# A change to a kernel

A Trainium2 kernel in raw Bass. Each change is traced through the code before it is run; then its result is given, and at the end why.

## The inputs

From the reference program:

~~~python
D_MODEL = 1024
BATCH = 1
SEQ = 1024
DEPTH = 1
DEC_BATCH = 8
DEC_SEQ = 8
PAST_LEN = 1024
PAGE_SIZE = 128
DIL_GROUPS = ((128, 1), (512, 4), (2048, 16))
N_GROUPS = 3
N_SLOTS = 8
HEAD_DIM = 64
ATT_W = N_GROUPS * N_SLOTS * HEAD_DIM
ATT_OUT = N_SLOTS * HEAD_DIM
ROPE_THETA = 10000.0
BAND_BLOCK = 128
D_CONV = D_MODEL
CONV_WIDTH = 3
PEER_HEADS = 8
PEER_N_KEYS = 128
PEER_N_EXPERTS = PEER_N_KEYS * PEER_N_KEYS
PEER_D_KEY = 256
PEER_TOPK = 16
PEER_CHUNK = 128
LN_EPS = 1e-5
DEEPNORM_ALPHA = (2.0 * DEPTH) ** 0.25
DEEPNORM_BETA = (8.0 * DEPTH) ** -0.25
N_IN = 3 * ATT_W + 3 * D_CONV + 2 * D_MODEL
NEG_INF = -1e30
kernel_name = "dilated_conv_peer_hybrid_step"
~~~

The reference program's inputs, by name, type and shape:

~~~text
x_prompt: float32 [1, 1024, 1024]
x_sample: float32 [8, 8, 1024]
cache_kv_w128: float32 [1, 8, 128, 2, 8, 64]
cache_kv_w512: float32 [1, 8, 512, 2, 8, 64]
cache_kv_w2048: float32 [1, 8, 1024, 2, 8, 64]
state_conv: float32 [1, 8, 2, 1024]
w_in: float32 [1, 1024, 9728]
conv_w: float32 [1, 3, 1024]
w_branch_attn: float32 [1, 512, 1024]
w_branch_conv: float32 [1, 1024, 1024]
w_out: float32 [1, 1024, 1024]
ln1_g: float32 [1, 1024]
ln1_b: float32 [1, 1024]
peer_w_q: float32 [1, 1024, 2048]
peer_keys_1: float32 [1, 128, 128]
peer_keys_2: float32 [1, 128, 128]
peer_u: float32 [1, 16384, 1024]
peer_v: float32 [1, 16384, 1024]
ln2_g: float32 [1, 1024]
ln2_b: float32 [1, 1024]
~~~

## The kernel

This version passes the check below. Parts that the changes do not touch are left out, as marked.

~~~python
import math
from contextlib import ExitStack
from dataclasses import dataclass
import numpy as np
import concourse.bass as bass
from concourse import mybir
from concourse.alu_op_type import AluOpType as ALU
ACT = mybir.ActivationFunctionType
F32 = mybir.dt.float32
F32R = mybir.dt.float32r
BF16 = mybir.dt.bfloat16
U32 = mybir.dt.uint32
AX = mybir.AxisListType
P = 128
D = 1024
KD = D // P
# ... lines 17 to 19 left out
T = SEQ + NS
NT = (T + P - 1) // P
PT = SEQ // P
SLOTS, HD, NG = 8, 64, 3
AW = SLOTS * HD
ATT_W = NG * AW
SP = SLOTS // 2
# ... lines 27 to 31 left out
HEADS, KEYS, TOPK = 8, 128, 16
# ... lines 33 to 36 left out
TA = GTILES * P
TB = T - TA
NST = 2 * DB
CS = NST + 3
# ... lines 41 to 55 left out
LATE = Half("B", GTILES, NT - GTILES, TA, TB, ((0, TB // 2), (TB // 2, TB // 2)), SEQ - TA)
# ... lines 57 to 62 left out
def split3(pe, out, lh, ll, rh, rl, first, last):
    pe.matmul(out, lh, rh, start=first, stop=False)
    pe.matmul(out, lh, rl, start=False, stop=False)
    return pe.matmul(out, ll, rh, start=False, stop=last)
def prompt_attn(nc, io, k):
    W3 = NG * P
    NC = 4
# ... lines 70 to 73 left out
    NU = len(units)
# ... lines 75 to 93 left out
    with ExitStack() as c:
        def sb(n, s, d=F32):
            return c.enter_context(nc.sbuf_tensor(n, s, d))
        def sem(n):
            return nc.alloc_semaphore(n)
# ... lines 99 to 104 left out
        tmp = sb("rope_tmp", [P, 2, W3])
# ... lines 106 to 109 left out
        with nc.sbuf_tensor("w_parts_k", [P, 2, KD, W3], F32R) as w2:
# ... lines 111 to 115 left out
        ps = c.enter_context(nc.psum_tensor("a_ps", [P, 8, 512], F32))
# ... lines 117 to 154 left out
        def _(sp):
# ... lines 156 to 166 left out
            def keep_rows(s, which, buf):
                for g in range(NG):
                    first = (SEQ - min(GROUPS[g][0], SEQ)) // P
                    cols = slice(g * P, (g + 1) * P)
# ... lines 171 to 252 left out
                st = mine[:, 0, where, h] if kind == "N" else mine[:, 1, r_tile(where), h]
# ... lines 254 to 339 left out
                st = mine[:, 0, where, h] if kind == "N" else mine[:, 1, r_tile(where), h]
# ... lines 341 to 347 left out
                dst = O[:, 0, where] if kind == "N" else O[:, 1, r_tile(where)]
# ... lines 349 to 439 left out
                q = where if kind == "N" else r_tile(where)
# ... lines 441 to 585 left out
def conv_gates(nc, io, k, half, y0, rows):
    UNITS = (0, 2, 1, 3, 4)
    NU, NC, N = len(UNITS), len(half.chunks), half.n
# ... lines 589 to 592 left out
    with ExitStack() as c:
        def sb(n, s, d=F32):
            return c.enter_context(nc.sbuf_tensor(n + half.name, s, d))
        def sem(n):
            return nc.alloc_semaphore(n + half.name)
# ... lines 598 to 605 left out
        ps = c.enter_context(nc.psum_tensor("c_ps" + half.name, [P, 8, 512], F32))
# ... lines 607 to 787 left out
def branches(nc, io, k, half, y0, rows):
    KW = SP + KD
    NC, N = len(half.chunks), half.n
    at_row = spread(y0, rows, [1] * KD)
    with ExitStack() as c:
        def sb(n, s, d=F32):
            return c.enter_context(nc.sbuf_tensor(n + half.name, s, d))
        def sem(n):
            return nc.alloc_semaphore(n + half.name)
# ... lines 797 to 804 left out
        ps = c.enter_context(nc.psum_tensor("r_ps" + half.name, [P, 8, 512], F32))
# ... lines 806 to 810 left out
        cols = slice(half.lo, half.lo + N)
# ... lines 812 to 899 left out
class Norm:
    def __init__(self, nc, c, name, gain, bias, affine):
        def sb(n, s):
            return c.enter_context(nc.sbuf_tensor(f"{name}_{n}", s, F32))
        def sem(n):
            return nc.alloc_semaphore(f"{name}_{n}")
# ... lines 906 to 919 left out
    def stats(self, dve, x, n, update):
        y = self.y[:n, x]
        dve.scalar_tensor_tensor(out=y, in0=self.res[:n, x], scalar=ALPHA, in1=update, op0=ALU.mult,
                                 op1=ALU.add).then_inc(self.summed, 1)
# ... lines 924 to 933 left out
    def scale(self, dve, t, x, n):
# ... lines 935 to 937 left out
        dve.scalar_tensor_tensor(out=self.y[:n, x], in0=self.y[:n, x], scalar=self.rstd[:n, x:x + 1], in1=self.bias[:n],
                                 op0=ALU.mult, op1=ALU.add).then_inc(self.ready, 1)
def mix_ln1(nc, io, k, half, y0, rows):
    TL = half.tiles
    at_row = spread(y0, rows, [1] * TL)
    with ExitStack() as c:
        def sb(n, s, d=F32):
            return c.enter_context(nc.sbuf_tensor(n + half.name, s, d))
        def sem(n):
            return nc.alloc_semaphore(n + half.name)
# ... lines 948 to 963 left out
        N = Norm(nc, c, "n1" + half.name, io["ln1_g"], io["ln1_b"], affine)
        ml = sb("m_l", [P, 2, KD, P], F32R)
        ps = c.enter_context(nc.psum_tensor("m_ps" + half.name, [P, 2, 2, D], F32))
# ... lines 967 to 974 left out
        hh, hl = k["h" + half.name + "h"], k["h" + half.name + "l"]
# ... lines 976 to 983 left out
        def _(sp):
            def load_residual(i):
                if i >= 2:
                    sp.wait_ge(N.summed, i - 1)
                sp.dma_start(N.res[:n_of(i), i % 2], x_rows(i)).then_inc(res_in[i % 2], 16)
# ... lines 989 to 992 left out
        def _(act):
# ... lines 994 to 1001 left out
            for kk in range(KD):
                act.wait_ge(wraw_in[kk], 16 * (1 if half is EARLY else 2))
                act.activation(wh[:, kk], wraw[:, kk], ACT.Copy).then_inc(w_hi, 1)
            act.wait_ge(N.eps_ready, 1)
            def turned(i):
                n = n_of(i)
                act.wait_ge(h_turned, i + 1)
                act.activation(hh[:, :, i * P:i * P + n], ps[:, 1, i % 2].rearrange("p (j n) -> p j n", j=KD)[:, :, :n],
                               ACT.Copy).then_inc(ht_hi, 1)
# ... lines 1011 to 1019 left out
        def _(dve):
            N.start(dve)
            def split(i):
                x, n = i % 2, n_of(i)
                dve.wait_ge(m_hi, i + 1)
                for part in range(2):
                    rng = slice(part * KD // 2, (part + 1) * KD // 2)
# ... lines 1027 to 1029 left out
            for kk in range(KD):
                dve.wait_ge(w_hi, kk + 1)
                dve.tensor_tensor(wl[:, kk], wraw[:, kk], wh[:, kk].bitcast(F32), ALU.subtract).then_inc(w_lo, 1)
            def turned(i):
                n = n_of(i)
                cols = slice(i * P, i * P + n)
                dve.wait_ge(ht_hi, i + 1)
                dve.tensor_tensor(hl[:, :, cols], ps[:, 1, i % 2].rearrange("p (j n) -> p j n", j=KD)[:, :, :n],
                                  hh[:, :, cols].bitcast(F32), ALU.subtract).then_inc(ht_lo, 1)
            for i in range(TL):
# ... lines 1040 to 1049 left out
                if i == 0:
                    dve.wait_ge(N.consts, 32)
# ... lines 1052 to 1057 left out
        def _(pool):
            for i in range(TL):
                x, n = i % 2, n_of(i)
                at = (half.first + i) * P
                pool.wait_ge(N.ready, i + 1)
                pool.dma_start(io["s_h"][at:at + n], N.y[:n, x]).then_inc(h_out[x], 16)
# ... lines 1064 to 1068 left out
        def _(pe):
            def turn(i):
                x, n = i % 2, n_of(i)
                pe.wait_ge(N.ready, i + 1)
# ... lines 1073 to 1077 left out
            for i in range(TL):
                x, n = i % 2, n_of(i)
                pe.wait_ge(m_lo, i + 1)
                if i >= 2:
                    pe.wait_ge(N.summed, i - 1)
                for a in range(2):
                    for kk in range(KD):
                        if i == a == 0:
                            pe.wait_ge(w_lo, kk + 1)
# ... lines 1087 to 1093 left out
def retrieve_early(nc, io, k):
    half = EARLY
    K = TOPK
    TL, N = half.tiles, half.n
# ... lines 1098 to 1107 left out
    with ExitStack() as c:
        def sb(n, s, d=F32):
            return c.enter_context(nc.sbuf_tensor(n, s, d))
        def sem(n):
            return nc.alloc_semaphore(n)
# ... lines 1113 to 1129 left out
        hot = sb("q_hotA", [P, 2, TL, K, K])
# ... lines 1131 to 1134 left out
        ex, tot, rtot = sb("exA", [P, 2, TL, K]), sb("totA", [P, TL]), sb("rtotA", [P, TL])
        count, one, tick = sb("count16A", [P, K]), sb("oneA", [P, 1]), sb("q_tickA", [P, 1])
        sel, eidf = sb("selA", [P, 3, TL, P]), sb("eid_fA", [P, TL, P])
# ... lines 1138 to 1141 left out
        hh, hl = k["hAh"], k["hAl"]
        ps = c.enter_context(nc.psum_tensor("q_psA", [P, 8, 512], F32))
# ... lines 1144 to 1203 left out
        def _(act):
            def split_w(h, x):
# ... lines 1206 to 1210 left out
                act.activation(wh[:, x], raw[:, x], ACT.Copy).then_inc(w_hi, 1)
            def query(h, x):
# ... lines 1213 to 1218 left out
                act.activation(qh[:, x], ps[:, QB_AT], ACT.Copy).then_inc(q_hi, 1)
            def scores(h):
                if h >= 2:
                    act.wait_ge(topped, h - 1)
                for x in range(2):
                    act.wait_ge(s_ready, 2 * h + x + 1)
                    act.activation(s1[:, h % 2, x], ps[:, SC_AT].rearrange("p (t n) -> p t n", n=P),
                                   ACT.Copy).then_inc(s_copied, 1)
            def weights(h):
                act.wait_ge(e_ready, h + 1)
                act.activation(ex[:, h % 2], ex[:, h % 2], ACT.Exp).then_inc(e_done, 1)
            def one_hot(h, x):
# ... lines 1231 to 1233 left out
                act.activation(hot[:, x], hot[:, x], ACT.Relu, bias=one[:], scale=-1.0).then_inc(hot_ready, 1)
            def copy_queries(b):
# ... lines 1236 to 1239 left out
                for h in range(2):
                    rng = slice(h * HD, (h + 1) * HD)
# ... lines 1242 to 1244 left out
                act.activation(KT[:, :, P:P + NEW], st[:, 1], ACT.Copy).then_inc(st_done, 1)
# ... lines 1246 to 1250 left out
            def copy_probs(b):
# ... lines 1252 to 1256 left out
                act.activation(PTs[:NEW, CT], ps[:NEW, 5, P:2 * P], ACT.Copy).then_inc(pt_done, 1)
            def copy_out(b):
# ... lines 1259 to 1262 left out
                act.activation(O[:], ps[:, 5, 2 * P:3 * P], ACT.Copy, scale=rden[:]).then_inc(o_copied, 1)
            def keep(b):
                act.wait_ge(o_turned, b + 1)
                for h in range(2):
                    rng = slice(h * HD, (h + 1) * HD)
# ... lines 1268 to 1273 left out
            act.activation(kh[:], ps[:, SC_AT, :2 * P].rearrange("p (x n) -> p x n", x=2), ACT.Copy).then_inc(keys_hi, 1)
# ... lines 1275 to 1304 left out
        def _(pool):
            def split_w(h, x):
# ... lines 1307 to 1309 left out
                pool.tensor_tensor(wl[:, x], raw[:, x], wh[:, x].bitcast(F32), ALU.subtract).then_inc(w_lo, 1)
            def query(h, x):
                pool.wait_ge(q_hi, 2 * h + x + 1)
                pool.tensor_tensor(ql[:, x], qf[:], qh[:, x].bitcast(F32), ALU.subtract).then_inc(q_lo, 1)
            def distances(h):
# ... lines 1315 to 1317 left out
                for x in range(2):
                    pool.tensor_tensor(hot[:, x], hlf[:, h % 2, x].unsqueeze(3).to_broadcast([P, TL, K, K]),
                                       count[:].unsqueeze(1).unsqueeze(1).to_broadcast([P, TL, K, K]),
                                       ALU.subtract).then_inc(dist_ready, 1)
            def look_up(h, x):
# ... lines 1323 to 1326 left out
                pool.tensor_tensor(hot[:, x, :, :, :K // 2], hot[:, x, :, :, :K // 2], hot[:, x, :, :, K // 2:],
                                   ALU.add).then_inc(looked_up, 1)
# ... lines 1329 to 1346 left out
        def _(dve):
# ... lines 1348 to 1350 left out
            dve.tensor_tensor(kl[:], ps[:, SC_AT, :2 * P].rearrange("p (x n) -> p x n", x=2), kh[:].bitcast(F32),
                              ALU.subtract).then_inc(keys_lo, 1)
# ... lines 1353 to 1367 left out
            def pairs(h):
# ... lines 1369 to 1378 left out
                dve.tensor_tensor(ex[:, p], sc[:], sc[:, :, 0:1].to_broadcast([P, TL, K]), ALU.subtract).then_inc(e_ready, 1)
# ... lines 1380 to 1390 left out
                dve.tensor_tensor(hlf[:, p, 1], posf[:, 0], first[:], ALU.subtract).then_inc(pos_ready, 1)
# ... lines 1392 to 1439 left out
        def _(pe):
# ... lines 1441 to 1448 left out
            def key_scores(h):
                for x in range(2):
# ... lines 1451 to 1455 left out
                    for t in range(TL):
                        cols = slice(t * P, (t + 1) * P)
# ... lines 1458 to 1491 left out
            def weigh_values(b):
# ... lines 1493 to 1496 left out
                for j in range(CT + 1):
                    for s in range(SP):
                        cols = slice(s * P, (s + 1) * P)
                        w, x = (PTs, V[:, j, cols]) if j < CT else (PTs[:NEW], new[:, 2, cols])
# ... lines 1501 to 1515 left out
            for i in range(HEADS + 1):
                if i < HEADS:
# ... lines 1518 to 1526 left out
                    turn(i + 1)
                if i < HEADS:
# ... lines 1529 to 1534 stand in the diff
    TL, N = half.tiles, half.n
    FULL = half.prompt // P
    NU = 2 * HEADS
    with ExitStack() as c:
        def sb(n, s, d=F32):
            return c.enter_context(nc.sbuf_tensor(n + half.name, s, d))
        def sem(n):
            return nc.alloc_semaphore(n + half.name)
# ... lines 1543 to 1546 left out
        qf = sb("q_full", [P, N])
        qh, ql = sb("q_h", [P, 2, N], F32R), sb("q_l", [P, 2, N], F32R)
# ... lines 1549 to 1554 left out
        hot = sb("q_hot", [P, 2, TL, K, K])
        sc = sb("best", [P, TL, K])
        pos, posf = sb("best_pos", [P, 3, TL, K], U32), sb("best_pos_f", [P, 3, TL, K])
        first = sb("row_first", [P, TL, K])
        hlf = sb("pos_parts_f", [P, 2, 2, TL, K])
        ex, tot, rtot = sb("ex", [P, 2, TL, K]), sb("tot", [P, TL]), sb("rtot", [P, TL])
# ... lines 1561 to 1567 stand in the diff
        w_hi, w_lo = sem("q_w_hi"), sem("q_w_lo")
        q_ready = sem("q_ready")
        q_hi, q_lo = sem("q_hi"), sem("q_lo")
        s_ready = sem("q_s_ready")
        s_copied = sem("q_s_copied")
        topped = sem("topped")
        e_ready, e_done = sem("e_ready"), sem("e_done")
        hot_free = sem("q_hot_free")
# ... lines 1576 to 1586 stand in the diff
            for i in (HEADS - 2, HEADS - 1):
                query(i, i % 2, i < HEADS - 1)
                choose(i - 2, i % 2)
            choose(HEADS - 2, 0)
            choose(HEADS - 1, 1)
        w_view = io["peer_w_q"][0].rearrange("(k p) (h x c) -> x h p k c", p=P, x=2, c=P)
        @block.sync
        def _(sp):
# ... lines 1595 to 1604 stand in the diff
            act.sem_inc(q_hi, NC)
            act.wait_ge(keys_turned, 1)
            act.activation(kh[:], ps[:, 7, :2 * P].rearrange("p (x n) -> p x n", x=2), ACT.Copy).then_inc(keys_hi, 1)
# ... lines 1608 to 1613 stand in the diff
                        act.wait_ge(q_ready, h * (2 * NC) + (x * NC + y + 1 + 2 * NC))
                        act.wait_ge(s_ready, h * 2 + (x + 1))
                        act.wait_ge(q_lo, h * (2 * NC) + (x * NC + y + 1))
                        act.activation(qf[:, a:a + w], ps[:, y, :w], ACT.Copy)
# ... lines 1618 to 1623 stand in the diff
                    act.activation(s1[:NS, p, x, FULL], ps[:NS, 4, :P], ACT.Copy).then_inc(s_copied, 1)
            def exp(h, p):
                act.wait_ge(e_ready, h + 1)
                act.activation(ex[:, p], ex[:, p], ACT.Exp).then_inc(e_done, 1)
            def one_hot(h):
                for x in range(2):
                    act.wait_ge(dist_ready, h * 2 + (x + 1))
                    act.activation(hot[:, x], hot[:, x], ACT.Square)
                    act.drain()
                    act.activation(hot[:, x], hot[:, x], ACT.Relu, bias=one[:], scale=-1.0).then_inc(hot_ready, 1)
            act.wait_ge(one_ready, 1)
            for x in range(2):
                split_w(0, x)
# ... lines 1637 to 1642 stand in the diff
            pool.sem_inc(w_lo, 2)
            pool.sem_inc(q_lo, NC)
            pool.memset(one[:], 1.0).then_inc(one_ready, 1)
            def split_w(h, x):
                pool.wait_ge(w_hi, h * 2 + (x + 1))
                pool.tensor_tensor(wl[:, x], raw[:, x], wh[:, x].bitcast(F32), ALU.subtract).then_inc(w_lo, 1)
            def queries(h, more=True):
                for x in range(2):
                    for y, (a, w) in enumerate(half.chunks):
                        pool.wait_ge(q_hi, h * (2 * NC) + (x * NC + y + 1 + NC))
                        pool.tensor_tensor(ql[:, x, a:a + w], qf[:, a:a + w], qh[:, x, a:a + w].bitcast(F32),
# ... lines 1654 to 1659 stand in the diff
                for x in range(2):
                    pool.tensor_tensor(hot[:, x], hlf[:, p, x].unsqueeze(3).to_broadcast([P, TL, K, K]),
                                       count[:].unsqueeze(1).unsqueeze(1).to_broadcast([P, TL, K, K]),
                                       ALU.subtract).then_inc(dist_ready, 1)
                for x in range(2):
                    pool.wait_ge(hot_ready, h * 2 + (x + 1))
                    pool.tensor_tensor(hot[:, x], hot[:, x], ixf[:, p, x].unsqueeze(2).to_broadcast([P, TL, K, K]),
                                       ALU.mult)
                    pool.drain()
                    pool.tensor_tensor(hot[:, x, :, :, :K // 2], hot[:, x, :, :, :K // 2], hot[:, x, :, :, K // 2:],
                                       ALU.add).then_inc(looked_up, 1)
# ... lines 1671 to 1681 left out
        def _(dve):
# ... lines 1683 to 1687 left out
            dve.tensor_tensor(kl[:], ps[:, 7, :2 * P].rearrange("p (x n) -> p x n", x=2), kh[:].bitcast(F32),
                              ALU.subtract).then_inc(keys_lo, 1)
# ... lines 1690 to 1700 left out
            def top(h, p):
# ... lines 1702 to 1706 left out
                for row, rows, cols, at in ((0, A, K, 0), (A, K - A, B, A * K)):
                    m = dve.tensor_tensor(cand[:, :, at:at + rows * cols].rearrange("p t (a b) -> p t a b", b=cols),
                                          v[:, 0, :, row:row + rows].unsqueeze(3).to_broadcast([P, TL, rows, cols]),
                                          v[:, 1, :, :cols].unsqueeze(2).to_broadcast([P, TL, rows, cols]), ALU.add)
# ... lines 1711 to 1715 left out
                dve.tensor_tensor(ex[:, p], sc[:], sc[:, :, 0:1].to_broadcast([P, TL, K]), ALU.subtract).then_inc(e_ready, 1)
# ... lines 1717 to 1721 left out
                dve.scalar_tensor_tensor(hlf[:, p, 0], posf[:, 2], float(A * K // B - A), posf[:, 1], ALU.subtract, ALU.max)
                dve.drain()
                dve.tensor_scalar(first[:], hlf[:, p, 0], float(B), float(A * K - A * B), ALU.mult, ALU.add)
# ... lines 1725 to 1727 left out
                dve.tensor_tensor(hlf[:, p, 1], posf[:, 0], first[:], ALU.subtract).then_inc(pos_ready, 1)
            def finish(h, p):
                dve.wait_ge(e_done, h + 1)
                dve.tensor_reduce(tot[:], ex[:, p], AX.X, ALU.add)
# ... lines 1732 to 1749 stand in the diff
            top(HEADS - 1, 1)
            finish(HEADS - 2, 0)
            for y in range(y0 + first_rows, y0 + first_rows + last_rows):
                row_step(dve, k, y)
            finish(HEADS - 1, 1)
        @block.tensor
        def _(pe):
            pe.sem_inc(q_ready, 2 * NC)
            pe.sem_inc(s_ready, 2)
            pe.wait_ge(consts, 48)
            for x in range(2):
# ... lines 1761 to 1767 stand in the diff
                        pe.wait_ge(q_hi, h * (2 * NC) + (x * NC + y + 1))
                        for kk in range(KD):
# ... lines 1770 to 1775 stand in the diff
                        n = rows_of(half.first + t)
# ... lines 1777 to 1782 stand in the diff
    NB = TB // GB
    NTB = LATE.tiles
    NGR = GB // GT
    RB = 4
    with ExitStack() as c:
        def sb(n, s, d=F32):
            return c.enter_context(nc.sbuf_tensor(n, s, d))
        def sem(n):
            return nc.alloc_semaphore(n)
        sel = k["sel"]
        selT = sb("selT", [P, 3, TB])
        count = sb("count", [P, P])
        hot = sb("hot", [P, RB, 2, GT, P])
        blk = sb("gate_block", [P, 2, P, GB])
        ps = c.enter_context(nc.psum_tensor("g_ps", [P, 8, 512], F32))
# ... lines 1798 to 1807 left out
        def _(sp):
            sp.dma_start(count[:], io["c_count"]).then_inc(count_in, 16)
            for e in range(2):
                sp.dma_start(k["u_raw"][:, e], io["peer_uT"][e]).then_inc(k["u_in"][e], 16)
# ... lines 1812 to 1817 left out
        def _(act):
            for y in range(NTB):
                n = rows_of(LATE.first + y)
                act.wait_ge(t_ready, y + 1)
                act.activation(selT[:, :, y * P:y * P + n], ps[:, 4 + y % 2, :3 * P].rearrange("p (w n) -> p w n", w=3)[:, :, :n],
                               ACT.Copy).then_inc(t_done, 1)
            act.wait_ge(count_in, 16)
            act.activation(ps[:, 6, :P], count[:], ACT.Copy).then_inc(count_ready, 1)
            def copy(i):
# ... lines 1827 to 1830 left out
                act.activation(blk[:, 1 - b % 2, :, at * GT:(at + 1) * GT].rearrange("p i t -> p t i"),
                               ps[:, i % RB].rearrange("p (t i) -> p t i", t=GT), ACT.Copy).then_inc(g_done, 1)
# ... lines 1833 to 1853 left out
        def _(pe):
            for y in range(NTB):
# ... lines 1856 to 1858 left out
                for w in range(3):
                    m = pe.transpose(ps[:, 4 + y % 2, w * P:w * P + n], sel[:n, w, y], k["ident"][:n, :n])
                m.then_inc(t_ready, 1)
            for i in range(NGRP):
# ... lines 1863 to 1865 left out
                for y in range(GT):
                    m = pe.matmul(ps[:, i % RB, y * P:(y + 1) * P], hot[:, i % RB, 0, y], hot[:, i % RB, 1, y],
                                  start=True, stop=True)
                m.then_inc(g_ready, 1)
def experts(nc, io, k, y0):
    GE = 8
    NGE = KEYS // GE
    NSL = 2 * KD
    NPAIR = KEYS // 2
    NB = TB // GB
    CW = TB // 2
    CS = GE + 2
    VR, VS = 4, 3
    at_row = spread(y0, NSTEP - y0, ([5] * GE + [3] * NSL) * NGE)
    with ExitStack() as c:
        def sb(n, s, d=F32):
            return c.enter_context(nc.sbuf_tensor(n, s, d))
        def sem(n):
            return nc.alloc_semaphore(n)
        sb("u_place", [P, 2, D])
        uraw, vraw = k["u_raw"], sb("v_raw", [P, VR, 4 * P])
        uh, ul = sb("u_h", [P, 2, D], F32R), sb("u_l", [P, 2, D], F32R)
        vh, vl = sb("v_h", [P, VS, 4 * P], F32R), sb("v_l", [P, VS, 4 * P], F32R)
        ch, cl = sb("coef_h", [P, CS, TB], F32R), sb("coef_l", [P, CS, TB], F32R)
        gate = sb("x_gate", [P, 2, NB, 2, GB])
# ... lines 1891 to 1897 stand in the diff
        a_ready = sem("a_ready")
        gelu_done = sem("gelu_done")
        c_full, c_hi, c_done = sem("c_full"), sem("c_hi"), sem("c_done")
# ... lines 1901 to 1903 left out
        u_view, v_view = io["peer_uT"], io["peer_vQ"]
        g_view = io["s_g"].rearrange("i p b n -> i p (b n)")
# ... lines 1906 to 1916 stand in the diff
                if p >= 2:
                    sp.wait_ge(c_full, 2 * p - 2)
# ... lines 1919 to 1941 left out
            for g in range(-1, NGE):
# ... lines 1943 to 1945 left out
                        move_tiles(slot)
                        slot += 1
# ... lines 1948 to 1953 stand in the diff
                        move_tiles(slot)
                        slot += 1
            sp.wait_ge(k["f_out"], 16 * GTILES)
# ... lines 1957 to 1973 stand in the diff
                if e >= CS:
                    act.wait_ge(o_ready, NSL * ((e - CS) // GE + 1))
                act.activation(ch[:, e % CS], tmp[:, e % 2], ACT.Copy).then_inc(c_hi, 1)
            def split_v(n):
# ... lines 1978 to 1982 left out
                act.activation(vh[:, n % VS], vraw[:, n % VR], ACT.Copy).then_inc(v_hi, 1)
# ... lines 1984 to 1991 left out
            for g in range(-1, NGE):
# ... lines 1993 to 1998 left out
                for j in range(GE):
                    e = GE * g + GE + 2 + j
                    if e <= KEYS:
# ... lines 2002 to 2004 left out
                    if e < KEYS:
# ... lines 2006 to 2012 left out
            for r in range(y0 + RING, NSTEP):
                fetch_rows(pool, k, io, r)
# ... lines 2015 to 2024 stand in the diff
                dve.wait_ge(v_hi, n + 1)
                dve.tensor_tensor(vl[:, n % VS], vraw[:, n % VR], vh[:, n % VS].bitcast(F32), ALU.subtract).then_inc(v_lo, 1)
            def coefs(e):
# ... lines 2028 to 2034 stand in the diff
                dve.wait_ge(c_hi, e + 1)
                dve.tensor_tensor(cl[:, e % CS], tmp[:, e % 2], ch[:, e % CS].bitcast(F32), ALU.subtract).then_inc(c_done, 1)
            def add(g, d):
                n = g * KD + d
                out = acc[:, d].rearrange("p (y n) -> p y n", y=2)
                new = ps[:, 4 + 2 * (n % 2):6 + 2 * (n % 2), :CW]
# ... lines 2041 to 2043 left out
                else:
                    dve.tensor_tensor(out, new, out, ALU.add).then_inc(o_added, 1)
# ... lines 2046 to 2056 left out
            for g in range(-1, NGE):
                if g >= 0:
                    for m in range(NSL):
                        if 1 <= m < NSL - 2:
                            split_v(g * NSL + m + 2)
                        if m >= 2 and m % 2 == 0:
                            add(g, m // 2 - 1)
                        rows(slot)
                        slot += 1
                    add(g, KD - 1)
                for j in range(GE):
                    e = GE * g + GE + 2 + j
                    if e <= KEYS:
                        coef_rest(e - 1)
                    if e < KEYS:
# ... lines 2072 to 2075 left out
                    if g < NGE - 1:
                        rows(slot)
                        slot += 1
# ... lines 2079 to 2091 stand in the diff
            def values(g, m):
                n, d, half = g * NSL + m, g * KD + m // 2, m % 2
                if m == 0:
                    pe.wait_ge(c_done, GE * (g + 1))
# ... lines 2096 to 2098 left out
                for y in range(2):
                    for b in range(4):
                        s, cols = (GE * g + 4 * half + b) % CS, slice(y * CW, (y + 1) * CW)
                        o = split3(pe, ps[:, 4 + 2 * (d % 2) + y, :CW], vh[:, n % VS, b * P:(b + 1) * P],
                                   vl[:, n % VS, b * P:(b + 1) * P], ch[:, s, cols], cl[:, s, cols],
# ... lines 2104 to 2107 left out
            for g in range(-1, NGE):
# ... lines 2109 to 2111 left out
                for j in range(GE):
                    if GE * g + GE + 2 + j < KEYS:
                        activations(GE * g + GE + 2 + j)
def ln2_out(nc, io, k):
    ORDER = tuple(range(GTILES, NT)) + tuple(range(GTILES))
    NY = 4
    with ExitStack() as c:
        def sb(n, s):
            return c.enter_context(nc.sbuf_tensor(n, s, F32))
        def sem(n):
            return nc.alloc_semaphore(n)
# ... lines 2123 to 2127 left out
        ps = c.enter_context(nc.psum_tensor("f_ps", [P, NY, D], F32))
# ... lines 2129 to 2134 left out
        def _(sp):
            for i, t in enumerate(ORDER):
# ... lines 2137 to 2140 left out
                if i == 0:
                    sp.dma_start(gain[:], io["ln2_g"].to_broadcast([P, D])).then_inc(consts, 16)
                    sp.dma_start(bias[:], io["ln2_b"].to_broadcast([P, D])).then_inc(consts, 16)
        @block.tensor
        def _(pe):
            pe.wait_ge(alpha_ready, 1)
            for i, t in enumerate(ORDER):
# ... lines 2148 to 2151 left out
                for a in range(2):
                    cols = slice(a * 512, (a + 1) * 512)
# ... lines 2154 to 2162 left out
        def _(dve):
# ... lines 2164 to 2172 left out
            def finish(i):
# ... lines 2174 to 2177 left out
                dve.scalar_tensor_tensor(out=H[:n, t], in0=ps[:n, i % NY], scalar=mv[:n, x, 0:1], in1=gain[:n],
                                         op0=ALU.subtract, op1=ALU.mult).then_inc(centred, 1)
                dve.drain()
                dve.scalar_tensor_tensor(out=H[:n, t], in0=H[:n, t], scalar=rstd[:n, x:x + 1], in1=bias[:n],
                                         op0=ALU.mult, op1=ALU.add).then_inc(done, 1)
# ... lines 2183 to 2205 left out
def program(nc, io, phases=99):
    def scratch(name, shape):
        io[name] = nc.dram_tensor(name, shape, F32).ap()
    scratch("s_qkv", (3, NG, DB, DS, AW))
    scratch("s_att", (SP, P, T))
    scratch("s_v", (SP, SEQ, 2 * P))
    scratch("s_stat", (SP, 2, SEQ, 4))
    scratch("s_gate", (2, KD, P, T))
# ... lines 2214 to 2219 stand in the diff
             "u_tail": c.enter_context(nc.sbuf_tensor("u_tail", [P, KD, 2], F32)),
             "cache_moved": c.enter_context(nc.semaphore("cache_moved"))}
        with ExitStack() as alias:
            for part in "hl":
                k["mB" + part] = alias.enter_context(nc.sbuf_tensor("merged_B" + part, [P, KD, TB], F32))
        for part in "hl":
            k["xB" + part] = k["hB" + part] = c.enter_context(nc.sbuf_tensor("tokens_B" + part, [P, KD, TB], F32R))
        ROWS = (("u_row", [P, RING, D], F32), ("v_row", [P, RING, D], F32), ("f_row", [P, D], F32),
                ("h_row", [P, 2, D], F32), ("gsel", [P, NROW], F32),
                ("dots", [P, 2, HB], F32), ("gelud", [P, 2, HB], F32), ("g_coef", [P, 2, HB], F32))
        words = sum(math.prod(shape[1:]) for _, shape, _ in ROWS)
        k["rows_words"], k["rows_rest"] = words, words - (KD + 3) * D
# ... lines 2232 to 2238 left out
        for n, count in (("urow_in", RING), ("vrow_in", RING), ("hrow_in", 2), ("u_in", 2)):
            k[n] = [nc.alloc_semaphore(f"{n}{x}") for x in range(count)]
        k["w_out"] = {}
        with ExitStack() as early:
            early.enter_context(nc.sbuf_tensor("before_w_out_A", [P, words + 2 * KD * TA], F32))
            k["w_out"]["A"] = early.enter_context(nc.sbuf_tensor("w_out_A", [P, KD, D], F32))
        with ExitStack() as early:
            early.enter_context(nc.sbuf_tensor("before_w_out_B", [P, words + 2 * KD * TB + (SP + KD) * P], F32))
            k["w_out"]["B"] = early.enter_context(nc.sbuf_tensor("w_out_B", [P, KD, D], F32))
# ... lines 2248 to 2263 left out
        with ExitStack() as alias:
            for part in "hl":
                k["mA" + part] = alias.enter_context(nc.sbuf_tensor("merged_A" + part, [P, KD, TA], F32))
# ... lines 2267 to 2275 left out
        c.enter_context(nc.sbuf_tensor("rows_place", [P, words], F32))
# ... lines 2277 to 2280 left out
        with ExitStack() as ret:
            k["sel"] = ret.enter_context(nc.sbuf_tensor("sel", [P, 3, LATE.tiles, P], F32))
            ret.enter_context(nc.sbuf_tensor("acc_rest", [P, KD * TB - 3 * LATE.tiles * P], F32))
            k["u_raw"] = ret.enter_context(nc.sbuf_tensor("u_raw", [P, 2, D], F32))
# ... lines 2285 to 2302 left out
def shape_constants():
# ... lines 2304 to 2319 left out
    cols = []
# ... lines 2321 to 2338 left out
    arrays, io = {}, {}
# ... lines 2340 to 2342 left out
        io[name] = nc.dram_tensor(f"in_{name}_dram", a.shape, _mybir.dt.from_np(a.dtype), kind="ExternalInput").ap()
# ... lines 2344 to 2361 left out
        io[name] = nc.dram_tensor(f"in_{name}_dram", a.shape, _mybir.dt.from_np(a.dtype), kind="ExternalInput").ap()
    for name, shape in _OUTS:
        io[name] = nc.dram_tensor(f"out_{name}_dram", shape, _mybir.dt.float32, kind="ExternalOutput").ap()
# ... lines 2365 to 2367 left out
~~~

## The check

Each version is built for the chip and then run in the instruction-level simulator with its race detector on. The run must end, and the outputs must be finite and agree with the reference within bounds. A version can fail by a data race, a semaphore race, a deadlock, NaN or inf, wrong values, a read of memory that it has not written, or a refusal by the build. The simulator fills memory that was never written with NaN and refuses most reads of bytes that still belong to an earlier tile. The race detector takes semaphore waits and drains, with what follows from them, as order. Queue order serves between TensorE's matmuls and transposes, except in the row-tile case below; on another engine it does not order a compute instruction's write after an earlier compute instruction's read, whatever the distance. It also counts as data races, when nothing orders them, two engines on one PSUM bank and 32-partition quadrant, reads included; two matmuls from different row tiles of one tiling mode into one bank and quadrant; and two Pool instructions in which different Q7 cores both read or both write the same 16 partitions, the cores being counted from each operand's start partition. A wait on an engine's compute instruction covers its earlier compute instructions. Most reads of SBUF or PSUM bytes last written under another tensor's name are refused, padding included.

## Change 1, to the kernel above

~~~diff
--- before.py
+++ after.py
@@ -1529,6 +1529,7 @@
                     key_scores(i)
                 if i >= 1:
                     turn_out(i - 1)
+MADE = tuple(range(9, KEYS, 8))
 def retrieve(nc, io, k, half, y0, first_rows, last_rows):
     K = TOPK
     NC = len(half.chunks)
@@ -1561,7 +1562,10 @@
         count, one, tick = sb("count16", [P, K]), sb("one", [P, 1]), sb("q_tick", [P, 1])
         sel = k["sel"]
         hh, hl = k["h" + half.name + "h"], k["h" + half.name + "l"]
+        uh, ul = sb("early_u_h", [P, D], F32R), sb("early_u_l", [P, D], F32R)
+        made = sb("made", [P, 2, N])
         ps = c.enter_context(nc.psum_tensor("q_ps" + half.name, [P, 8, 512], F32))
+        NM = len(MADE)
         consts = sem("q_consts")
         keys_turned, keys_hi, keys_lo = sem("keys_turned"), sem("keys_hi"), sem("keys_lo")
         raw_in = [sem(f"q_raw_in{x}") for x in range(2)]
@@ -1576,11 +1580,17 @@
         one_ready = sem("one_ready")
         pos_ready = sem("pos_ready")
         dist_ready, hot_ready, looked_up = sem("dist_ready"), sem("q_hot_ready"), sem("looked_up")
+        early_u_in = [sem(f"early_u_in{x}") for x in range(2)]
+        early_u_hi, early_u_lo = sem("early_u_hi"), sem("early_u_lo")
+        early_ready, early_gelu = sem("early_ready"), sem("early_gelu")
+        made_out = [sem(f"made_out{x}") for x in range(2)]
         block = c.enter_context(nc.Block(no_gpsimd_drain=True))
+        def block_at(h, x):
+            return 2 * (h - 1) + x
         def over_heads(eng, query, choose):
             query(0, 0, True)
             query(1, 1, True)
-            with eng.Fori(0, (HEADS - 4) // 2) as q:
+            for q in range((HEADS - 4) // 2):
                 for p in range(2):
                     query(q * 2 + (p + 2), p, True)
                     choose(q * 2 + p, p)
@@ -1595,10 +1605,26 @@
             sp.dma_start(keys[:, 0], io["peer_keys_1"][0]).then_inc(consts, 16)
             sp.dma_start(keys[:, 1], io["peer_keys_2"][0]).then_inc(consts, 16)
             sp.dma_start(count[:], io["c_count"][:, :K]).then_inc(consts, 16)
-            with sp.Fori(0, HEADS) as h:
+            def load_early_u(i):
+                if i >= 2:
+                    sp.wait_ge(early_u_lo, i - 1)
+                sp.dma_start(k["u_raw"][:, i % 2], io["peer_uT"][MADE[i]]).then_inc(early_u_in[i % 2], 16)
+            def store_made(i):
+                sp.wait_ge(early_gelu, i + 1)
+                sp.dma_start(io["s_made"][i], made[:, i % 2]).then_inc(made_out[i % 2], 16)
+            for h in range(HEADS):
                 for x in range(2):
                     sp.wait_ge(w_lo, h * 2 + (x + 1))
                     sp.dma_start(raw[:, x], w_view[x, h]).then_inc(raw_in[x], 16)
+                    if h >= 1:
+                        load_early_u(block_at(h, x))
+                        if h >= 2:
+                            store_made(block_at(h, x) - 2)
+            load_early_u(NM - 1)
+            for i in range(NM - 3, NM):
+                store_made(i)
+            for x in range(2):
+                sp.wait_ge(made_out[x], 16 * ((NM + 1 - x) // 2))
         @block.scalar
         def _(act):
             act.sem_inc(s_copied, 1)
@@ -1608,6 +1634,17 @@
             def split_w(h, x):
                 act.wait_ge(raw_in[x], (h + 1) * 16)
                 act.activation(wh[:, x], raw[:, x], ACT.Copy).then_inc(w_hi, 1)
+            def early_split(i):
+                act.wait_ge(early_u_in[i % 2], 16 * (i // 2 + 1))
+                if i >= 1:
+                    act.wait_ge(early_ready, i)
+                act.activation(uh[:], k["u_raw"][:, i % 2], ACT.Copy).then_inc(early_u_hi, 1)
+            def early_gelus(i):
+                act.wait_ge(early_ready, i + 1)
+                if i >= 2:
+                    act.wait_ge(made_out[i % 2], 16 * (i // 2))
+                act.activation(made[:, i % 2].rearrange("p (y n) -> p y n", y=2), ps[:, 5:7, :N // 2],
+                               ACT.Gelu).then_inc(early_gelu, 1)
             def sides(h, p, more=True):
                 for x in range(2):
                     for y, (a, w) in enumerate(half.chunks):
@@ -1618,6 +1655,11 @@
                         act.activation(qh[:, x, a:a + w], ps[:, y, :w], ACT.Copy).then_inc(q_hi, 1)
                     if more:
                         split_w(h + 1, x)
+                    if h >= 1:
+                        early_gelus(block_at(h, x))
+                        early_split(block_at(h, x) + 1)
+                    elif x == 1:
+                        early_split(0)
                     act.wait_ge(topped, h + 1)
                     act.wait_ge(s_ready, h * 2 + (x + 3))
                     act.activation(s1[:, p, x, :FULL], ps[:, 3].rearrange("p (t n) -> p t n", n=P), ACT.Copy)
@@ -1637,6 +1679,7 @@
             row_gelus(act, k, y0, y0 + first_rows)
             over_heads(act, sides,
                        lambda i, p: (exp(i, p), one_hot(i)))
+            early_gelus(NM - 1)
             row_gelus(act, k, y0 + first_rows, y0 + first_rows + last_rows)
         @block.gpsimd
         def _(pool):
@@ -1654,6 +1697,13 @@
                                            ALU.subtract).then_inc(q_lo, 1)
                     if more:
                         split_w(h + 1, x)
+                    if h >= 1:
+                        early_split(block_at(h, x) + 1)
+                    elif x == 1:
+                        early_split(0)
+            def early_split(i):
+                pool.wait_ge(early_u_hi, i + 1)
+                pool.tensor_tensor(ul[:], k["u_raw"][:, i % 2], uh[:].bitcast(F32), ALU.subtract).then_inc(early_u_lo, 1)
             def look_up(h, p):
                 pool.wait_ge(pos_ready, h + 1)
                 pool.wait_ge(hot_free, h + 1)
@@ -1732,18 +1782,18 @@
                 dve.drain()
                 dve.reciprocal(rtot[:], tot[:])
                 dve.drain()
-                dve.tensor_tensor(sel[:, 2, :, bass.ds(h * K, K)], ex[:, p],
+                dve.tensor_tensor(sel[:, 2, :, h * K:(h + 1) * K], ex[:, p],
                                   rtot[:].unsqueeze(2).to_broadcast([P, TL, K]), ALU.mult)
                 dve.wait_ge(looked_up, h * 2 + 2)
                 dve.memset(tick[:], 0.0)
                 for x in range(2):
-                    dve.tensor_reduce(sel[:, x, :, bass.ds(h * K, K)], hot[:, x, :, :, :K // 2], AX.X, ALU.add)
+                    dve.tensor_reduce(sel[:, x, :, h * K:(h + 1) * K], hot[:, x, :, :, :K // 2], AX.X, ALU.add)
                 dve.drain()
                 dve.sem_inc(hot_free, 1)
             for y in range(y0, y0 + first_rows):
                 row_step(dve, k, y)
             top(0, 0)
-            with dve.Fori(0, (HEADS - 2) // 2) as q:
+            for q in range((HEADS - 2) // 2):
                 for p in range(2):
                     top(q * 2 + (p + 1), 1 - p)
                     finish(q * 2 + p, p)
@@ -1761,7 +1811,18 @@
                 m = pe.transpose(ps[:, 7, x * P:(x + 1) * P], keys[:, x], k["ident"][:])
             m.then_inc(keys_turned, 1)
             pe.wait_ge(keys_lo, 1)
-            with pe.Fori(0, HEADS) as h:
+            def early_activations(i):
+                pe.wait_ge(early_u_lo, i + 1)
+                if i >= 1:
+                    pe.wait_ge(early_gelu, i)
+                for y in range(2):
+                    for kk in range(KD):
+                        cols = slice(kk * P, (kk + 1) * P)
+                        rng = slice(y * N // 2, (y + 1) * N // 2)
+                        m = split3(pe, ps[:, 5 + y, :N // 2], uh[:, cols], ul[:, cols], hh[:, kk, rng], hl[:, kk, rng],
+                                   kk == 0, kk == KD - 1)
+                m.then_inc(early_ready, 1)
+            for h in range(HEADS):
                 for x in range(2):
                     pe.wait_ge(w_lo, h * 2 + (x + 3))
                     for y, (a, w) in enumerate(half.chunks):
@@ -1770,6 +1831,8 @@
                             m = split3(pe, ps[:, y, :w], wh[:, x, kk], wl[:, x, kk], hh[:, kk, a:a + w],
                                        hl[:, kk, a:a + w], kk == 0, kk == KD - 1)
                         m.then_inc(q_ready, 1)
+                    if h >= 1:
+                        early_activations(block_at(h, x))
                     pe.wait_ge(q_lo, h * (2 * NC) + ((x + 2) * NC))
                     pe.wait_ge(s_copied, h * 2 + (x + 1))
                     for t in range(TL):
@@ -1777,6 +1840,7 @@
                         m = split3(pe, ps[:n, 3 + t // 4, (t % 4) * P:(t % 4 + 1) * P], qh[:, x, t * P:t * P + n],
                                    ql[:, x, t * P:t * P + n], kh[:, x], kl[:, x], True, True)
                     m.then_inc(s_ready, 1)
+            early_activations(NM - 1)
 GB = 64
 GT = 4
 def build_gates(nc, io, k):
@@ -1891,7 +1955,8 @@
         tmp = sb("x_tmp", [P, 2, TB])
         acc = k["acc"]
         ps = c.enter_context(nc.psum_tensor("e_ps", [P, 8, 512], F32))
-        u_in = k["u_in"]
+        u_in, made_in = k["u_in"], sem("made_in")
+        nth = {e: n for n, e in enumerate(e for e in range(KEYS) if e not in MADE)}
         v_in = [sem(f"v_in{x}") for x in range(VR)]
         gate_in = [sem(f"xg_in{x}") for x in range(2)]
         u_hi, u_lo = sem("u_hi"), sem("u_lo")
@@ -1906,11 +1971,16 @@
         @block.sync
         def _(sp):
             def load_u(e):
-                if e >= KEYS:
+                if e not in nth:
                     return
-                if e >= 2:
-                    sp.wait_ge(u_lo, e - 1)
-                sp.dma_start(uraw[:, e % 2], u_view[e]).then_inc(u_in[e % 2], 16)
+                n = nth[e]
+                if n >= 2:
+                    sp.wait_ge(u_lo, n - 1)
+                sp.dma_start(uraw[:, n % 2], u_view[e]).then_inc(u_in[n % 2], 16)
+            def load_made(e):
+                if e in MADE:
+                    sp.wait_ge(c_done, e - 1)
+                    sp.dma_start(tmp[:, e % 2], io["s_made"][MADE.index(e)]).then_inc(made_in, 16)
             def load_gate(p):
                 if p >= NPAIR:
                     return
@@ -1948,6 +2018,7 @@
                 for j in range(GE):
                     e = GE * g + GE + 2 + j
                     load_u(e + 2)
+                    load_made(e + 1)
                     if j % 2 == 0:
                         load_gate(e // 2 + 1)
                     if g < NGE - 1:
@@ -1957,17 +2028,21 @@
         @block.scalar
         def _(act):
             def split_u(e):
-                if e >= KEYS:
+                if e not in nth:
                     return
-                act.wait_ge(u_in[e % 2], 16 * (e // 2 + 1))
-                if e >= 2:
-                    act.wait_ge(a_ready, e - 1)
-                act.activation(uh[:, e % 2], uraw[:, e % 2], ACT.Copy).then_inc(u_hi, 1)
+                n = nth[e]
+                act.wait_ge(u_in[n % 2], 16 * (n // 2 + 1))
+                if n >= 2:
+                    act.wait_ge(a_ready, n - 1)
+                act.activation(uh[:, n % 2], uraw[:, n % 2], ACT.Copy).then_inc(u_hi, 1)
             def gelu(e):
-                act.wait_ge(a_ready, e + 1)
+                if e not in nth:
+                    return
+                n = nth[e]
+                act.wait_ge(a_ready, n + 1)
                 if e >= 2:
                     act.wait_ge(c_done, e - 1)
-                act.activation(tmp[:, e % 2].rearrange("p (y n) -> p y n", y=2), ps[:, 2 * (e % 2):2 * (e % 2) + 2, :CW],
+                act.activation(tmp[:, e % 2].rearrange("p (y n) -> p y n", y=2), ps[:, 2 * (n % 2):2 * (n % 2) + 2, :CW],
                                ACT.Gelu).then_inc(gelu_done, 1)
             def coef_hi(e):
                 act.wait_ge(c_full, e + 1)
@@ -2015,10 +2090,11 @@
         @block.vector
         def _(dve):
             def split_u(e):
-                if e >= KEYS:
+                if e not in nth:
                     return
-                dve.wait_ge(u_hi, e + 1)
-                dve.tensor_tensor(ul[:, e % 2], uraw[:, e % 2], uh[:, e % 2].bitcast(F32), ALU.subtract).then_inc(u_lo, 1)
+                n = nth[e]
+                dve.wait_ge(u_hi, n + 1)
+                dve.tensor_tensor(ul[:, n % 2], uraw[:, n % 2], uh[:, n % 2].bitcast(F32), ALU.subtract).then_inc(u_lo, 1)
             def split_v(n):
                 if n >= NGE * NSL:
                     return
@@ -2028,7 +2104,10 @@
                 p, w = divmod(e, 2)
                 if w == 0:
                     dve.wait_ge(gate_in[p % 2], 16 * (p // 2 + 1))
-                dve.wait_ge(gelu_done, e + 1)
+                if e in MADE:
+                    dve.wait_ge(made_in, 16 * (MADE.index(e) + 1))
+                else:
+                    dve.wait_ge(gelu_done, nth[e] + 1)
                 t3 = tmp[:, w].rearrange("p (b t) -> p b t", t=GB)
                 dve.tensor_tensor(t3, t3, gate[:, p % 2, :, w], ALU.mult).then_inc(c_full, 1)
             def coef_rest(e):
@@ -2079,13 +2158,16 @@
         @block.tensor
         def _(pe):
             def activations(e):
-                pe.wait_ge(u_lo, e + 1)
-                if e >= 2:
-                    pe.wait_ge(gelu_done, e - 1)
+                if e not in nth:
+                    return
+                n = nth[e]
+                pe.wait_ge(u_lo, n + 1)
+                if n >= 2:
+                    pe.wait_ge(gelu_done, n - 1)
                 for y in range(2):
                     for kk in range(KD):
                         cols = slice(kk * P, (kk + 1) * P)
-                        m = split3(pe, ps[:, 2 * (e % 2) + y, :CW], uh[:, e % 2, cols], ul[:, e % 2, cols],
+                        m = split3(pe, ps[:, 2 * (n % 2) + y, :CW], uh[:, n % 2, cols], ul[:, n % 2, cols],
                                    k["hBh"][:, kk, y * CW:(y + 1) * CW], k["hBl"][:, kk, y * CW:(y + 1) * CW],
                                    kk == 0, kk == KD - 1)
                 m.then_inc(a_ready, 1)
@@ -2214,6 +2296,7 @@
     scratch("s_h", (T, D))
     scratch("s_g", (KEYS // 2, P, TB // GB, 2 * GB))
     scratch("s_f", (TA, D))
+    scratch("s_made", (len(MADE), P, TB))
     with ExitStack() as c:
         k = {"ident": c.enter_context(nc.sbuf_tensor("ident", [P, P], F32)),
              "eid": c.enter_context(nc.sbuf_tensor("eid", [P, NROW], U32)),
~~~

### Trace

1. The diff, in its order.
- `MADE = tuple(range(9, KEYS, 8))`: 9, 17, ..., 121, fifteen blocks.
- `retrieve`: new SBUF `early_u_h`, `early_u_l` ([P, D] each) and `made` [P, 2, N]; eight semaphores; `Fori` replaced by Python `for`.
- Sync: `load_early_u` into `k["u_raw"]`, `store_made` to DRAM `s_made`, tail waits on `made_out`.
- Scalar and gpsimd: `early_split`, and `early_gelus` over PSUM banks 5 and 6.
- Vector: `bass.ds` becomes a plain slice. Tensor: `early_activations` into banks 5 and 6.
- `experts`: `nth` renumbers the u ring; `load_made` writes `tmp` and increments `made_in`; the waits become n-based.
- `program`: scratch `s_made` (15, P, TB).

2. Shapes. `ps[:NS, 4, :P]` for tile `FULL`, beside bank `3 + t // 4`, fits five tiles. T = 1088 then gives TB = N = 576, chunks of 288 and NC = 2. `ps[:, 5 + y, :N // 2]` is 288 fp32 = 1152 bytes, inside one 2 KiB bank. `rng` gives 0:288 and 288:576. Queries use banks 0 and 1, scores 3 and 4, keys 7; 5 and 6 have no other printed user. The operands are F32R from SBUF, like the query matmuls.

3. Coverage. `block_at` runs 0..13 for h = 1..7, and the tail adds 14. Stores in the loop are `block_at - 2` for h = 2..7, so 0..11; the tail `range(12, 15)` adds 12, 13, 14. The final waits are 16*8 for slot 0 (even i, eight stores) and 16*7 for slot 1 (seven). Counts agree.

4. Is `uh`, a single buffer, overwritten early? `act.wait_ge(early_ready, i)` holds split i until PE finished i-1. PE i-1 itself waited `early_u_lo >= i`, so Pool's read of `uh` is past too. Pool writes `ul` for i after `early_u_hi >= i + 1`, which follows that same PE completion. Closed for both.

5. `u_raw[:, i % 2]`: load 2 waits `early_u_lo >= 1`, which follows Pool's subtract 0, and that followed ACT's copy 0. Load 14 waits 13, the subtract of block 12. No two loads on one `early_u_in` semaphore are in flight together, as the DMA page of the Trainium skill requires for safe counting. Writer and reader use the same name. The last loads are consumed before SP leaves: `made_out` -> gelu 14 -> `early_ready` 15 -> `early_u_lo` 15. `build_gates` may refill both slots.

6. `made` and PSUM. Gelu 2 waits `made_out[0] >= 16`, store 0 landed; gelu 14 waits 112, store 12 landed. PE i waits `early_gelu >= i`, so banks 5 and 6 have been read before they are rewritten, and ACT reads only after `early_ready >= i + 1`, incremented by the last matmul. TensorE matmuls complete in program order, so that one increment covers both banks. No collision.

7. Does the new chain cycle? First trips: SP (1,0) loads raw and early 0; (1,1) loads raw and early 1. ACT (0,1) performs split 0 after `split_w(1,1)`, and Pool follows. PE (1,0) issues its query, then early 0 with `early_u_lo` 1. ACT (1,0) does its query copies, `split_w(2,0)` and gelu 0. Raw (2,0) is issued by SP before `store_made(0)`, so SP waiting for gelu 0 does not withhold what ACT needs. ACT then splits 1, since `early_ready` is 1, and only afterwards waits for scores.

8. Middle trip, h = 4, x = 1, block 7. SP load 7 needs `early_u_lo` 6, block 5, subtracted at unit (3,0). Store 5 needs gelu 5, at ACT unit (3,1), after `split_w(4,1)`, whose raw was issued just before. PE early 7 needs block 7 split at unit (4,0) and gelu 6, also at (4,0) ahead of ACT's score wait. PE puts early 7 before its scores, so ACT's order matches. Pool splits inside `queries`, before `look_up`.

9. Last trip. At h = 7 `more` is false. ACT (7,1) does gelu 13 and split 14, needing load 14, which SP issues after `early_u_lo` 13 (Pool unit (6,1)). PE tail 14 needs `early_gelu` 14, given by gelu 13. ACT tail gelu 14 needs store 12, preceded on SP by load 14 only. No cycle.

10. Unrolled loops: `range(2)` and `range(3)` reproduce the trip counts, and `h` and `q` are plain integers, so slices such as `h * K:(h + 1) * K` are legal. Both `early_split` functions exist before `over_heads` calls them.

11. `experts` u ring. Numbers: e = 8 -> n = 8, e = 9 skipped, e = 10 -> n = 9, e = 18 -> n = 16. Load 10 waits `u_lo >= 8`, slot 1's earlier user n = 7. Split n waits `a_ready >= n - 1`, PE waits `gelu_done >= n - 1`, and gelu uses banks `2 * (n % 2)`, as PE does. Skipped blocks increment none of these. The preloads 0 and 1 keep n = e.

12. `tmp` stays indexed by e. Is `tmp[:, 1]` free when block 9 arrives? `sp.wait_ge(c_done, e - 1)` asks 8: block 7's `coef_rest`, which also waited `c_hi`, so both readers are past. `coefs(9)` waits `made_in >= 16`. Gelu 11 waits `c_done >= 10`, after block 9. Block 17's load waits `c_done` 16, after `coefs(9)` consumed the first DMA, so `made_in` never has two in flight. Block 121 (n/a in `nth`) has index 14 and waits 240.

13. Can SP hang on that wait? At step e = 8 it has already done `load_u(10)`; gate 4 was loaded at step 6; gate 5 follows the wait. `coef_rest(7)` is first in DVE's step 8 and uses gate 3 and u block 7. For block 17, step 16 needs `coef_rest(15)`, with gate 7 loaded at step 12. SP's printed steps load no v tiles. DVE's omitted step lines could hold more, and the v-load placement is left out; nothing printed makes `coef_rest` depend on later SP work.

14. Data: `s_made[i]` holds Gelu of the same three-product sum over `peer_uT[MADE[i]]` and the same `hB` halves, laid out [P, 576] like `tmp`. It is written in full, and SP waited for landing before the later reads.

15. Space: `retrieve` grows by 4096 + 4096 + 4608 = 12800 bytes. The omitted allocations prevent a full total, though the printed `experts` set (coef pair alone 46080 bytes) is far heavier than that of `retrieve`. Semaphores grow by nine; the total cannot be formed.

16. Weighing. No fault appears. The riskiest new access is the DMA into `tmp[:, e % 2]` between engine users, closed by `sp.wait_ge(c_done, e - 1)` with `made_in`. The remaining doubt is in totals of SBUF and semaphores and in omitted schedule lines. The forecast is a pass.

Verdict before the run: it passes the check (chance of passing: 84 in 100).

### Result

The version passed the check. It also gave the right result on a Trainium2 chip.

## Why change 1 passed

A near version failed with a semaphore race:

~~~text
SemaphoreRace: Activation (I-18546) waits for semaphore $199 made_outB >= 192, which can be met by SP (I-18144) (incremented it to 192) and also by SP (I-18148) (incremented it to 208): on hardware the wait may pass after either.
~~~

From that version to this one:

~~~diff
--- before.py
+++ after.py
@@ -1583,5 +1583,6 @@
         early_u_in = [sem(f"early_u_in{x}") for x in range(2)]
         early_u_hi, early_u_lo = sem("early_u_hi"), sem("early_u_lo")
-        early_ready, early_gelu, made_out = sem("early_ready"), sem("early_gelu"), sem("made_out")
+        early_ready, early_gelu = sem("early_ready"), sem("early_gelu")
+        made_out = [sem(f"made_out{x}") for x in range(2)]
         block = c.enter_context(nc.Block(no_gpsimd_drain=True))
         def block_at(h, x):
@@ -1611,5 +1612,5 @@
             def store_made(i):
                 sp.wait_ge(early_gelu, i + 1)
-                sp.dma_start(io["s_made"][i], made[:, i % 2]).then_inc(made_out, 16)
+                sp.dma_start(io["s_made"][i], made[:, i % 2]).then_inc(made_out[i % 2], 16)
             for h in range(HEADS):
                 for x in range(2):
@@ -1623,5 +1624,6 @@
             for i in range(NM - 3, NM):
                 store_made(i)
-            sp.wait_ge(made_out, 16 * NM)
+            for x in range(2):
+                sp.wait_ge(made_out[x], 16 * ((NM + 1 - x) // 2))
         @block.scalar
         def _(act):
@@ -1641,5 +1643,5 @@
                 act.wait_ge(early_ready, i + 1)
                 if i >= 2:
-                    act.wait_ge(made_out, 16 * (i - 1))
+                    act.wait_ge(made_out[i % 2], 16 * (i // 2))
                 act.activation(made[:, i % 2].rearrange("p (y n) -> p y n", y=2), ps[:, 5:7, :N // 2],
                                ACT.Gelu).then_inc(early_gelu, 1)
~~~

The riskiest point is the reuse of the two `made` slots. Store i leaves after `sp.wait_ge(early_gelu, i + 1)`, and gelu i rewrites a slot only once store i-2 has landed.

With one `made_out`, gelu 13 waited for 16 * 12 = 192. Store 12 needs only gelu 12, so it can be in flight with store 11 at that wait. The message says so: 192 can be met by the increment to 192 (the twelfth store, 11) and by the one to 208 (store 12).

Here `made_out[i % 2]` is waited at `16 * (i // 2)`: gelu 13 asks slot 1 for 96, which stores 1, 3, ..., 11 make. Store 13 cannot add to it, since it waits for gelu 13. So each semaphore has at most one store in flight at its wait. The deciding rule is in the message and in the Trainium skill's DMA page: one semaphore per in-flight slot, because a later DMA's engine completions can fill an earlier one's count.

Why 192 was the value named is not shown.

The trace in hindsight. The forecast was right. Step 6 decided it, with `made_out[0] >= 16` for gelu 2 and 112 for gelu 14. It did not ask whether two stores can share a semaphore, which step 5 did ask for `early_u_in`. The last step named the DMA into `tmp` as riskiest, though the near version failed at `made_out`.

Step 2's T and TB rest on left-out lines; so do step 13's doubt over v loads and step 15's remark that `experts` is far heavier than `retrieve`. The pass settles that SBUF and semaphores fit and that the left-out schedule closes no cycle.

To carry over. When DMA stores from a two-slot buffer signal completion, check whether the next slot's store can be issued both before the wait on the earlier one passes and before the earlier one has landed; if it can, give each slot its own semaphore, with waits counted per slot.
